# A change to a kernel

A Trainium2 kernel in raw Bass. Each change is traced through the code before it is run; then its result is given, and at the end why.

## The inputs

From the reference program:

~~~python
D_MODEL = 1024
BATCH = 1
SEQ = 512
DEPTH = 1
D_MIX = D_MODEL
CONV_CH = D_MIX // 2
CONV_GROUPS = 8
CONV_K = 3
ATT_HEADS = 8
ATT_W = D_MIX - CONV_CH
HEAD_DIM = ATT_W // ATT_HEADS
Q_BLOCK = 128
PROJ_COLS = 3 * CONV_CH + 3 * ATT_W + ATT_HEADS
PEER_HEADS = 8
N_KEYS = 128
N_EXPERTS = N_KEYS * N_KEYS
PEER_TOPK = 16
D_KEY = 256
TOKEN_CHUNK = 128
EPS = 1e-6
kernel_name = "hymba_conv_fox_peer_adaln_block"
_drawn_inputs = setup_inputs
def setup_inputs(seed: int = 0) -> dict:
    key = jax.random.key(seed)
    ks = jax.random.split(key, 17)
    nrm = jax.random.normal
    f32 = jnp.float32
    return {
        "x": nrm(ks[0], (BATCH, SEQ, D_MODEL), f32),
        "c": nrm(ks[1], (BATCH, D_MODEL), f32),
        "w_ada": nrm(ks[2], (DEPTH, D_MODEL, 6 * D_MODEL), f32) * (0.5 * D_MODEL ** -0.5),
        "b_ada": 0.01 * nrm(ks[3], (DEPTH, 6 * D_MODEL), f32),
        "norm1_g": 1.0 + 0.02 * nrm(ks[4], (DEPTH, D_MODEL), f32),
        "w_in": nrm(ks[5], (DEPTH, D_MODEL, PROJ_COLS), f32) * D_MODEL ** -0.5,
        "b_fgate": jax.random.uniform(ks[6], (DEPTH, ATT_HEADS), f32, 1.0, 4.0),
        "conv_w": nrm(ks[7], (DEPTH, CONV_K, CONV_CH), f32) * CONV_K ** -0.5,
        "q_norm_g": 1.0 + 0.02 * nrm(ks[8], (DEPTH, HEAD_DIM), f32),
        "k_norm_g": 1.0 + 0.02 * nrm(ks[9], (DEPTH, HEAD_DIM), f32),
        "w_out": nrm(ks[10], (DEPTH, D_MIX, D_MODEL), f32) * D_MIX ** -0.5,
        "norm2_g": 1.0 + 0.02 * nrm(ks[11], (DEPTH, D_MODEL), f32),
        "w_peer_q": nrm(ks[12], (DEPTH, D_MODEL, PEER_HEADS * D_KEY), f32) * D_MODEL ** -0.5,
        "sub_keys_1": nrm(ks[13], (DEPTH, N_KEYS, D_KEY // 2), f32) * (D_KEY // 2) ** -0.5,
        "sub_keys_2": nrm(ks[14], (DEPTH, N_KEYS, D_KEY // 2), f32) * (D_KEY // 2) ** -0.5,
        "expert_u": nrm(ks[15], (DEPTH, N_EXPERTS, D_MODEL), f32) * D_MODEL ** -0.5,
        "expert_v": nrm(ks[16], (DEPTH, N_EXPERTS, D_MODEL), f32) * 0.5,
    }
def setup_inputs(seed=0):
    import zlib
    import numpy as np
    out = dict(_drawn_inputs(seed))
    spreads = {}
    factors = {'b_ada': 3.659,
     'norm1_g': 4.715,
     'q_norm_g': 64.0,
     'k_norm_g': 64.0,
     'norm2_g': 39.632,
     'b_fgate': 16.799}
    for name, (base, spread) in spreads.items():
        noise = np.random.default_rng([zlib.crc32(name.encode()), seed]).standard_normal(out[name].shape)
        drawn = base * np.exp(spread * noise) if base else spread * noise
        out[name] = __import__('jax').numpy.asarray(drawn.astype(out[name].dtype))
    for name, factor in factors.items():
        out[name] = (out[name] * factor).astype(out[name].dtype)
    return out
~~~

## The kernel

This version passes the check below. Parts that the changes do not touch are left out, as marked.

~~~python
from contextlib import ExitStack
import concourse.bass as bass
from concourse import mybir
F32 = mybir.dt.float32
F32R = mybir.dt.float32r
BF16 = mybir.dt.bfloat16
U32 = mybir.dt.uint32
ALU = mybir.AluOpType
ACT = mybir.ActivationFunctionType
AX = mybir.AxisListType
P = 128
D = 1024
T = 512
DK = D // P
TT = T // P
HEADS = 8
HD = 64
CT = 4
TOPK = 16
NK = 128
# ... lines 21 to 24 left out
RING = 4
LINE = 1024
AREA = 107 * 1024 + 256
C_V, C_Q, C_CONV, C_OUT, C_PEER, C_U, C_E = 0, 4, 12, 24, 32, 48, 176
ADA = 48
LATE_PARTS = (2, 4, 5, 3)
HEAD_TILES = (2, 2, 4, 2, 2, 4, 2, 2)
OUT_TILES = (2, 2, 2, 2, 2, 1, 1, 0)
ADA_RING = 2
ADA_SUMMED = (7, 8)
# ... lines 35 to 50 stand in the diff
        def sem(name):
            return ctx.enter_context(nc.semaphore(name))
        mod = sb("mod", [P, ADA], F32)
        stat = sb("stat", [P, 2, 4, TT], F32)
        gs = sb("gs", [P, 2, DK], F32)
        ident = sb("ident", [P, P], F32)
        ones = sb("ones", [P, P], F32)
        head_ones = sb("head_ones", [P, P], F32)
        keys = sb("keys", [P, 2, NK], F32)
        iota_key = sb("iota_key", [P, NK], F32)
        identb = sb("identb", [P, P], BF16)
        maskb = sb("maskb", [P, P], BF16)
        raw = sb("raw", [P, RING, D], F32)
        whi = sb("whi", [P, RING, D], F32R)
        wlo = sb("wlo", [P, RING, D], F32R)
        xt = sb("xt", [P, DK, T], F32)
# ... lines 67 to 77 left out
        def at(name, kib, shape, dt):
            n = 4 if dt != BF16 else 2
            for d in shape[1:]:
                n *= d
            assert area + kib * 1024 + n <= area + AREA, (name, area, kib, n)
            return nc.alloc_sbuf_tensor_at(name, shape, dt, offset=int(area + kib * 1024))
# ... lines 84 to 127 left out
        top_i = at("top_i", 34, [P, TT, 2 * PH, TOPK], U32)
        picked = at("picked", 8, [P, 3, T], F32)
        slots = at("slots", 14, [P, 2, T], F32)
        gate_hi = at("gate_hi", 18, [P, T], F32R)
        gate_lo = at("gate_lo", 20, [P, T], F32R)
# ... lines 133 to 135 left out
        slot_of = at("slot_of", 86, [P, TOPK, PH * TOPK], BF16)
        index_of = at("index_of", 96, [P, 2, TOPK, PH], BF16)
        best = at("best", 97, [P, PH, TOPK], F32)
        pos = at("pos", 97.5, [P, PH * TOPK], U32)
        pos_ab = at("pos_ab", 98, [P, 2, PH * TOPK], U32)
        pos_of = at("pos_of", 99, [P, 2, PH * TOPK], BF16)
        esum = at("esum", 100, [P, 2, TT * PH], F32)
        gout = at("gout", 0, [P, RING, T], F32)
# ... lines 144 to 154 stand in the diff
        hi_ready = sem("hi_ready")
        lo_ready = sem("lo_ready")
        chunk_used = sem("chunk_used")
        small_in = sem("small_in")
        x_in = sem("x_in")
        wfg_in = sem("wfg_in")
        keys_in = sem("keys_in")
        consts = sem("consts")
# ... lines 163 to 224 left out
        slots_taken = sem("slots_taken")
        gate_hi_ready = sem("gate_hi_ready")
        gelu_done = sem("gelu_done")
        gelu_stored = [sem(f"gelu_stored{s}") for s in range(RING)]
        onehot_ready = sem("onehot_ready")
        scat_done = sem("scat_done")
        scat_hi_taken = sem("scat_hi_taken")
        scat_added = sem("scat_added")
        gate_stored = [sem(f"gate_stored{b}") for b in range(2)]
        gate_in = [sem(f"gate_in{b}") for b in range(2)]
        gin_in = [sem(f"gin_in{s}") for s in range(RING)]
# ... lines 236 to 241 stand in the diff
        QK_BANKS = (0, 1, 2, 7)
        def sh(part, k):
            return mod[:, part * DK + k:part * DK + k + 1]
        before, twice = 2, (2, 5)
        def step_chunks(h):
            first = before + h + sum(h > k for k in twice)
            return [first] + ([first + 1] if h in twice else [])
        def chunks_to_take(h):
            return [before - 1] if h == 0 else step_chunks(h - 1)
        def head_tiles(h):
            return range(sum(HEAD_TILES[:h]), sum(HEAD_TILES[:h + 1]))
        def out_tiles(j):
            first = sum(HEAD_TILES) + sum(OUT_TILES[:j])
            return range(first, first + OUT_TILES[j])
        def lo_parts(n, k):
            if n == 0 and k < DK // 2:
                return alo_first_ready, k + 1
            return alo_ready, n * DK + k + 1 - DK // 2
        def conv_bank(n):
            return (6, 5)[n] if n < before else n % 2
        def conv_taken(n):
            return ((cgate_ready, z_ready, yconv_ready)[n % 3], n // 3 + 1)
        def groups_after(m):
# ... lines 265 to 274 stand in the diff
            def load(c, slot, lo_before):
                if lo_before is not None:
                    sp.wait_ge(lo_ready, lo_before)
                sp.dma_start(raw[:, slot, :], w_front[c]).then_inc(raw_loaded[slot], 16)
            def load_front(c):
                load(c, c % RING, c - RING + 1 if c >= RING else None)
            sp.dma_start(sm[:, :], small).then_inc(small_in, 16)
            sp.dma_start(xt[:, :, :], x_t).then_inc(x_in, 16)
            def ada_rows(k, part):
                return w_ada[k * P:(k + 1) * P, part * D:(part + 1) * D]
            for half in range(2):
                for k in range(DK):
                    rows = w_ada[k * P:(k + 1) * P, 0:2 * D].rearrange("p (s c) -> p s c", s=2)
                    sp.dma_start(ada1[:, half * DK + k, :].rearrange("p (s c) -> p s c", s=2),
                                 rows[:, :, half * D // 2:(half + 1) * D // 2]).then_inc(ada1_in[half * DK + k], 16)
# ... lines 290 to 295 left out
            sp.wait_ge(ada1_summed, 2)
            sp.dma_start(wfg[:, :], w_fg).then_inc(wfg_in, 16)
            sp.dma_start(keys[:, :, :], sub_keys).then_inc(keys_in, 16)
            for c in range(RING, C_CONV + before + RING):
                load_front(c)
            sp.wait_ge(qk_ready, 2 * CT)
            def ada_load(a):
                if a >= ADA_RING:
                    sp.wait_ge(ada2_used, a - ADA_RING + 1)
# ... lines 305 to 316 left out
                    ada_load(a)
                load_front(C_OUT + RING + j)
            for c in range(C_OUT + RING + DK, C_U + 7):
                load_front(c)
            def u_step(e, q, s):
                load(C_U + 7 + e, (s + 3) % RING, C_U + 4 + e)
                sp.wait_ge(gelu_done, e + 3)
# ... lines 324 to 330 stand in the diff
            with sp.Fori(0, (U_C - U_B) // BODY_CHUNKS) as i:
                for m in range(BODY_CHUNKS):
                    u_step(i * BODY_CHUNKS + (U_B + m), i * (BODY_CHUNKS // RING) + (U_B + m) // RING, m % RING)
                    for j in groups_after(m):
# ... lines 335 to 347 stand in the diff
                sp.wait_ge(gelu_stored[s], 32)
                gin_load(s, s)
            for e in range(U_C, NK):
                u_step(e, e // RING, e % RING)
            for s in range(RING):
                sp.wait_ge(gelu_stored[s], 16 * (NK // RING + 1))
            def v_step(e, s, chunk=True, ahead=True, group=None):
                if chunk:
                    load(C_E + 7 + e, (s + 3) % RING, C_E + 4 + e)
                if group is not None:
                    sp.wait_ge(prod_ready, e)
                    gate_load(group, (s // GROUP + 1) % 2)
                if ahead:
                    sp.wait_ge(prod_ready, e + 1)
# ... lines 362 to 370 left out
            for j in range(DK):
                sp.wait_ge(out_ready, j + 1)
                sp.dma_start(out_t[j * P:(j + 1) * P, :], xt[:, j, :]).then_inc(stored, 16)
            sp.wait_ge(stored, 16 * DK)
        @block.gpsimd
        def _(pool):
            g = nc.gpsimd
            g.memset(ones[:, :], 1.0).then_inc(consts, 1)
            g.memset(ident[:, :], 0.0).then_inc(consts, 1)
            g.memset(identb[:, :], 0.0).then_inc(consts, 1)
            g.memset(head_ones[:, :], 0.0).then_inc(consts, 1)
            g.memset(maskb[:, :], 0.0).then_inc(consts, 1)
            g.memset(zbuf[:, 0:2], 0.0).then_inc(consts, 1)
            g.iota(iota_key[:, :], [[1, NK]], base=0, channel_multiplier=0,
                   allow_small_or_imprecise_dtypes=True).then_inc(consts, 1)
            g.iota(iota_slot[:, :], [[1, TOPK]], base=0, channel_multiplier=0,
                   allow_small_or_imprecise_dtypes=True).then_inc(consts, 1)
            pool.wait_ge(consts, 8)
            g.affine_select(out=ident[:, :], in_=ident[:, :], compare_op=ALU.not_equal, fill=1.0, base=0,
                            pattern=[[-1, P]], channel_multiplier=1).then_inc(consts, 1)
            g.affine_select(out=identb[:, :], in_=identb[:, :], compare_op=ALU.not_equal, fill=1.0, base=0,
                            pattern=[[-1, P]], channel_multiplier=1).then_inc(consts, 1)
            g.affine_select(out=maskb[:, :], in_=maskb[:, :], compare_op=ALU.is_ge, fill=MASKED, base=0,
                            pattern=[[-1, P]], channel_multiplier=1).then_inc(consts, 1)
            for b in range(P // HD):
                part = slice(b * HD, (b + 1) * HD)
                pool.wait_ge(consts, 11 + b)
                g.memset(head_ones[part, part], 1.0).then_inc(consts, 1)
            def lo_part(c, s):
                pool.wait_ge(hi_ready, c + 1)
                g.tensor_tensor(wlo[:, s, :], raw[:, s, :], whi[:, s, :].bitcast(F32), ALU.subtract)\
                 .then_inc(lo_ready, 1)
            g.memset(pick[:, :], 0.0).then_inc(consts, 1)
            pool.wait_ge(consts, 14)
            g.affine_select(out=pick[:, :].rearrange("p (h m) -> p h m", m=P),
# ... lines 406 to 411 stand in the diff
                    for k in (2 * c, 2 * c + 1):
# ... lines 413 to 421 stand in the diff
            def split(c, slot, loads, used):
                act.wait_ge(raw_loaded[slot], 16 * loads)
                if used is not None:
                    act.wait_ge(chunk_used, used)
                a.activation(whi[:, slot, :], raw[:, slot, :], ACT.Copy).then_inc(hi_ready, 1)
            def split_front(c):
                split(c, c % RING, c // RING + 1, c - RING + 1 if c >= RING else None)
            act.sem_inc(gelu_done, 2)
            act.sem_inc(scat_added, 2)
            for s in range(RING):
                act.sem_inc(gelu_stored[s], 16)
            for b in range(2):
                act.sem_inc(gate_stored[b], 16)
            act.wait_ge(small_in, 16)
            a.activation(silu[:, 0, :], sm[:, SM_C:SM_C + DK], ACT.Exp, scale=-1.0).then_inc(exp_c, 1)
            def square(out, k):
                a.activation(out, xt[:, k, :], ACT.Square).then_inc(sq_ready, 1)
            def norm_root(n, out, bank):
                act.wait_ge(ss_ready, n + 1)
                a.activation(out, ps[:, bank, :], ACT.Sqrt, bias=eps[:, :], scale=1.0 / D).then_inc(std_ready, 1)
            def modulated_hi(n, k, part):
                act.wait_ge(hraw_ready, n * DK + k + 1)
                if n == 0 and k < DK // 2:
# ... lines 445 to 449 left out
                    a.activation(ahi[:, k, :], hfull[:, k % 2, :], ACT.Copy).then_inc(ahi_ready, 1)
                    return
                a.activation(ahi[:, k, :], (hraw, hraw2)[n][:, k % 2, :], ACT.Identity, bias=sh(part, k)).then_inc(ahi_ready, 1)
# ... lines 453 to 467 left out
            a.activation(wfg_hi[:, :], wfg[:, :], ACT.Copy).then_inc(wfg_hi_ready, 1)
            act.wait_ge(consts, 13)
            a.activation(head_ones_r[:, :], head_ones[:, :], ACT.Copy).then_inc(head_ones_ready, 1)
# ... lines 471 to 473 left out
            for t in range(TT):
                a.activation(vt[:, t, :], ps[:, t, :], ACT.Copy).then_inc(v_taken, 1)
# ... lines 476 to 485 left out
            for i in range(2 * CT):
# ... lines 487 to 494 left out
                a.activation(qsq_hi[:, i % 2, :], sq[:, i % 2, :], ACT.Copy).then_inc(qsq_hi_ready, 1)
                if i >= 1:
                    head_root(i - 1)
                if i == 1:
                    act.wait_ge(neg_f_ready, 1)
                    a.activation(neg_hi[:, :], neg_f[:, :], ACT.Copy).then_inc(neg_hi_ready, 1)
            def decay_take(h):
                act.wait_ge(decay_done, h + 1)
                a.activation(decay[:, h % 2, :], ps[:, 3, :], ACT.Copy).then_inc(decay_ready, 1)
            def conv_part(n):
                act.wait_ge(chunk_used, C_CONV + n + 1)
                i = n // 3
                if n % 3 == 0:
                    if i >= 1:
                        act.wait_ge(z_ready, i)
                    a.activation(cgate[:, :], ps[:, conv_bank(n), :], ACT.Copy).then_inc(cgate_ready, 1)
                elif n % 3 == 2:
                    act.wait_ge(yconv_ready, i + 1)
                    a.activation(yhi[:, i, :], yconv[:, :], ACT.Copy).then_inc(yconv_hi, 1)
# ... lines 514 to 519 left out
            for h in range(HEADS + 1):
                if h < HEADS:
                    split_front(C_CONV + step_chunks(h)[0] + 3)
                if h >= 1:
                    for k in range(TT):
# ... lines 525 to 527 left out
                        a.activation(probs_t[k][:, :], ps[:, 4 + k % 2, k * P:T], ACT.Copy).then_inc(pt_taken, 1)
# ... lines 529 to 541 left out
                if h >= 2 and h % 2 == 0:
                    act.wait_ge(pv_done, h)
                    a.activation(yhi[:, CT + h // 2 - 1, :], ps[:, 6, :], ACT.Copy).then_inc(att_hi, 1)
# ... lines 545 to 553 left out
            def scores_take(c):
# ... lines 555 to 557 left out
                a.activation(scores[:, c % SCORE_RING, :], ps[:, 2 + c % 2, :], ACT.Copy).then_inc(scores_taken, 1)
            for c in range(2 * PH):
# ... lines 560 to 563 left out
                a.activation(pq[:, c % 2, :], ps[:, c % 2, :], ACT.Copy).then_inc(pq_taken, 1)
# ... lines 565 to 567 left out
            def u_step(e, q, s):
                split(None, (s + 3) % RING, q + (C_U // RING + 1 + (s >= 1)), e + C_U)
                act.wait_ge(chunk_used, e + (C_U + 1))
                act.wait_ge(gelu_stored[s], 16 * (q + 1))
                a.activation(gout[:, s, :], ps[:, 6 + s % 2, :], ACT.Gelu).then_inc(gelu_done, 1)
            with act.Fori(0, U_A2 // RING) as i:
                for s in range(RING):
                    u_step(i * RING + s, i, s)
            act.wait_ge(topk_done, 1)
            a.activation(picked[:, 2, :], picked[:, 2, :], ACT.Exp).then_inc(gate_exp, 1)
            for e in range(U_A2, U_B):
# ... lines 579 to 585 stand in the diff
                    a.activation(group_gates(s, half), group_sums(0, half), ACT.Copy).then_inc(scat_hi_taken, 1)
            with act.Fori(0, (U_C - U_B) // BODY_CHUNKS) as i:
                for m in range(BODY_CHUNKS):
                    u_step(i * BODY_CHUNKS + (U_B + m), i * (BODY_CHUNKS // RING) + (U_B + m) // RING, m % RING)
                    for j in groups_after(m):
                        if j % GROUP == 0:
                            act.wait_ge(gate_stored[j // GROUP % 2], 16 * (i * (BODY_GROUPS // GROUP // 2) + (j // GROUP // 2 + 1)))
                        take_scatter(i * BODY_GROUPS + j, j)
            with act.Fori(U_C // RING, NK // RING - 1) as i:
                for s in range(RING):
                    u_step(i * RING + s, i, s)
            def prod_hi(e, s, used):
                act.wait_ge(prod_ready, e + 1)
                if used:
                    act.wait_ge(chunk_used, e + (C_E - RING + 1))
                a.activation(phi[:, s % RING, :], prod[:, s % 2, :], ACT.Copy).then_inc(phi_ready, 1)
# ... lines 602 to 617 left out
        def _(dve):
# ... lines 619 to 622 left out
            dve.drain()
            v.reciprocal(silu[:, 2, :], silu[:, 1, :])
            v.tensor_scalar(gqs[:, :], sm[:, SM_GQ:SM_GQ + 1], float(HD) ** -0.5, None, ALU.mult)
            dve.drain()
            v.tensor_tensor(silu[:, 0, :], sm[:, SM_C:SM_C + DK], silu[:, 2, :], ALU.mult).then_inc(silu_ready, 1)
            def add_square(k):
# ... lines 629 to 631 left out
                else:
                    dve.drain()
                    v.tensor_tensor(sqsum[:, :], sqsum[:, :], sq2[:, k % 2, :], ALU.add).then_inc(sq_added, 1)
# ... lines 635 to 637 left out
            def make_hraw(n, k):
# ... lines 639 to 642 left out
                v.scalar_tensor_tensor((hraw, hraw2)[n][:, k % 2, :], xt[:, k, :], gs[:, n, k:k + 1],
                                       (rstd, rstd2)[n][:, :],
                                       ALU.mult, ALU.mult).then_inc(hraw_ready, 1)
            def make_alo(n, k, part):
                dve.wait_ge(ahi_ready, n * DK + k + 1)
                v.scalar_tensor_tensor(alo[:, k, :], (hraw, hraw2)[n][:, k % 2, :], sh(part, k),
                                       ahi[:, k, :].bitcast(F32),
                                       ALU.add, ALU.subtract).then_inc(alo_ready, 1)
# ... lines 651 to 663 left out
            def take_mod(n, done, bank=7):
                first = LATE_PARTS[n] * DK
                dve.wait_ge(adasum_done, done)
                v.tensor_tensor(mod[:, first:first + DK], ps[:, bank, first:first + DK],
                                sm[:, SM_BADA + first:SM_BADA + first + DK], ALU.add).then_inc(mod_ready, 1)
            def first_ada(half, k):
                dve.wait_ge(ada1_in[half * DK + k], 16)
                dve.drain()
                ada_term(adasum1[:, half, :, :].rearrange("p s c -> p (s c)"), k, ada1[:, half * DK + k, :],
                         ada1_summed if k == ADA_SUMMED[half] - 1 else None)
            def first_mod(half):
# ... lines 675 to 677 left out
                v.tensor_tensor(columns(mod[:, 0:2 * DK]), columns(ps[:, 7, 0:2 * DK]),
                                columns(sm[:, SM_BADA:SM_BADA + 2 * DK]), ALU.add).then_inc(mod_ready, 1)
                dve.drain()
# ... lines 681 to 683 left out
                dve.drain()
# ... lines 685 to 696 left out
            v.tensor_tensor(wfg_lo[:, :], wfg[:, :], wfg_hi[:, :].bitcast(F32), ALU.subtract).then_inc(wfg_lo_ready, 1)
            dve.wait_ge(fg_done, 1)
            v.tensor_scalar(fz[:, 0, :], ps[0:HEADS, 5, :], sm[0:HEADS, SM_BF:SM_BF + 1], None, ALU.add)
            dve.drain()
            v.tensor_scalar(fz[:, 1, :], fz[:, 0, :], -1.0, None, ALU.mult)
            v.tensor_scalar(fz[:, 5, :], fz[:, 0, :], 0.0, None, ALU.min)
            dve.drain()
# ... lines 704 to 707 left out
            dve.drain()
# ... lines 709 to 716 left out
            def head_normed(i):
                dve.drain()
                dve.wait_ge(qstd_ready, i + 1)
                v.reciprocal(rstd[:, :], std[:, i % 2, :])
                dve.drain()
                dst, g1 = (qn, gqs[:, :]) if i < CT else (kn, sm[:, SM_GK:SM_GK + 1])
                v.scalar_tensor_tensor(dst[:, i % CT, :], ps[:, QK_BANKS[i % 4], :], g1, rstd[:, :],
                                       ALU.mult, ALU.mult).then_inc(qk_ready, 1)
# ... lines 725 to 757 left out
            def ada_late(tiles):
                for a in tiles:
# ... lines 760 to 762 left out
                    dve.drain()
# ... lines 764 to 769 left out
            for h in range(HEADS + 1):
                b = h % 2
                if h < HEADS:
# ... lines 773 to 781 left out
                    dve.drain()
                    v.tensor_scalar(stat[:, b, 1, :], stat[:, b, 0, :], -1.0, None, ALU.mult).then_inc(max_ready, 1)
# ... lines 784 to 787 left out
                if h < HEADS:
                    dve.wait_ge(exp_ready, 4 * h + 4)
                    v.reciprocal(stat[:, b, 3, :], stat[:, b, 2, :])
                    dve.drain()
                    for q in range(TT):
                        last = v.tensor_scalar(probs[b][q][:, :], probs[b][q][:, :], stat[:, b, 3, q:q + 1], None,
                                               ALU.mult)
                    last.then_inc(probs_ready, 1)
# ... lines 796 to 802 left out
            dve.drain()
# ... lines 804 to 814 left out
            dve.drain()
            modulated(1, 3, 0, DK)
            take_mod(2, 4, bank=6)
            def rank_scores(c):
# ... lines 819 to 823 left out
                dve.drain()
# ... lines 825 to 828 left out
                dve.drain()
                for t in range(TT):
                    v.max(top_v[:, t, c, 8:16], rest[t])
                dve.drain()
                for t in range(TT):
                    last = v.max_index(top_i[:, t, c, 8:16], top_v[:, t, c, 8:16], rest[t])
                last.then_inc(scores_ranked, 1)
            for c in range(2 * PH):
                rank_scores(c)
            dve.drain()
            v.tensor_copy(slot_of[:, :, :], iota_slot[:, :].unsqueeze(2).to_broadcast([P, TOPK, PH * TOPK]))
            for t in range(TT):
# ... lines 841 to 844 left out
                dve.drain()
# ... lines 846 to 850 left out
                dve.drain()
# ... lines 852 to 854 left out
                dve.drain()
                for h in range(PH):
                    v.max(best[:, h, 8:16], cand_b[:, h, :])
                dve.drain()
# ... lines 859 to 862 left out
                dve.drain()
                v.tensor_scalar(pos_ab[:, 0, :], pos[:, :], 4, None, ALU.logical_shift_right)
                v.tensor_scalar(pos_ab[:, 1, :], pos[:, :], TOPK - 1, None, ALU.bitwise_and)
                dve.drain()
# ... lines 867 to 869 left out
                dve.drain()
# ... lines 871 to 873 left out
                dve.drain()
                by_slot = hit[:, :, :, :].rearrange("p k a (s h) -> p (k a) s h", h=PH)
                v.tensor_tensor(by_slot, by_slot,
                                index_of[:, :, :, :].rearrange("p k a h -> p (k a) h").unsqueeze(2)
                                .to_broadcast([P, 2 * TOPK, TOPK, PH]), ALU.mult)
                for n in (8, 4, 2):
                    dve.drain()
                    v.tensor_tensor(hit[:, :, 0:n, :], hit[:, :, 0:n, :], hit[:, :, n:2 * n, :], ALU.add)
                dve.drain()
                v.tensor_tensor(picked[:, 0:2, t * P:(t + 1) * P].rearrange("p k (h s) -> p k s h", h=PH),
                                hit[:, :, 0, :].rearrange("p k (s h) -> p k s h", h=PH),
                                hit[:, :, 1, :].rearrange("p k (s h) -> p k s h", h=PH), ALU.add)
                dve.drain()
            v.memset(esum[:, :, :], 0.0).then_inc(topk_done, 1)
            dve.wait_ge(gate_exp, 1)
            grouped = picked[:, 2, :].rearrange("p (g a) -> p g a", a=TOPK)
            v.tensor_reduce(esum[:, 0, :], grouped, AX.X, ALU.add)
            dve.drain()
            v.reciprocal(esum[:, 1, :], esum[:, 0, :])
# ... lines 893 to 903 stand in the diff
            def take_tokens(i):
                dve.drain()
                for k in range(2):
                    v.tensor_copy(tok[:, k, :], slots[:, k, bass.ts(i, taken)])
                v.tensor_copy(tok[:, 2, :], gate_hi[:, bass.ts(i, taken)].bitcast(F32))
                v.tensor_copy(tok[:, 3, :], gate_lo[:, bass.ts(i, taken)].bitcast(F32))
                dve.drain()
            def make_onehots(g, s):
                dve.wait_ge(scat_done, g * 2 + 2)
                wide = [P, TOK_GROUP, NK]
                tokens = slice(s * TOK_GROUP, (s + 1) * TOK_GROUP)
                first, second, hi, lo = (tok[:, m, tokens].unsqueeze(2).to_broadcast(wide) for m in range(4))
                key = iota_key[:, :].unsqueeze(1).to_broadcast(wide)
                same, o = same_key[:, s % 2, :, :], onehot[:, s % 2, :, :]
                v.tensor_tensor(same, key, first, ALU.is_equal)
                v.tensor_tensor(o[:, :, 0:NK], key, second, ALU.is_equal)
                dve.drain()
                v.tensor_tensor(o[:, :, NK:2 * NK], same, hi, ALU.mult)
                v.tensor_tensor(o[:, :, 2 * NK:3 * NK], same, lo, ALU.mult).then_inc(onehot_ready, 1)
            def add_lo(g, s):
                for half in range(2):
                    dve.wait_ge(scat_hi_taken, g * 2 + (half + 1))
                    v.tensor_tensor(group_gates(s, half), group_gates(s, half), group_sums(1, half), ALU.add)\
                     .then_inc(scat_added, 1)
            def scatter_steps(i, final=False):
                for s in range(TAKE_GROUPS):
                    if s + 1 < TAKE_GROUPS:
                        make_onehots(i * TAKE_GROUPS + (s + 1), s + 1)
                    elif not final:
                        take_tokens(i + 1)
                        make_onehots(i * TAKE_GROUPS + TAKE_GROUPS, 0)
# ... lines 935 to 941 stand in the diff
            def make_prod(e, q, s):
                dve.wait_ge(gin_in[s % RING], 16 * (q + 1))
                if e is not None:
                    dve.wait_ge(plo_ready, e - 1)
                t0 = s % GROUP * TOK_BLOCK
                v.tensor_tensor(prod[:, s % 2, :].rearrange("p (b t) -> p b t", t=TOK_BLOCK),
                                gin[:, s % RING, :].rearrange("p (b t) -> p b t", t=TOK_BLOCK),
                                gates[:, s // GROUP, :, t0:t0 + TOK_BLOCK], ALU.mult).then_inc(prod_ready, 1)
            def gates_landed(q8, s):
                if s % GROUP == 0:
                    dve.wait_ge(gate_in[s // GROUP], 16 * (q8 + 1))
            def prod_lo(e, s):
# ... lines 954 to 975 stand in the diff
                 .then_inc(out_ready, 1)
        @block.tensor
        def _(pe):
            mm = nc.tensor.matmul
            pe.sem_inc(scat_done, 4)
            def column(k):
                return slice(k * P, (k + 1) * P)
            def product(out, pairs):
                for n, ((shi, slo), (mhi, mlo)) in enumerate(pairs):
                    mm(out, shi, mhi, start=n == 0, stop=False)
                    mm(out, shi, mlo, start=False, stop=False)
                    last = mm(out, slo, mhi, start=False, stop=n == len(pairs) - 1)
                return last
            def weights(slot, k):
                return whi[:, slot, column(k)], wlo[:, slot, column(k)]
# ... lines 991 to 994 left out
            def project_as_ready(chunks, outs, hi, lo, waits):
                for n, (k, hi_wait, lo_wait) in enumerate(waits):
                    def lo_product(c, out):
                        last = mm(out, weights(c % RING, k)[0], lo[:, k, :], start=False, stop=n == DK - 1)
                        if n == DK - 1:
                            last.then_inc(chunk_used, 1)
                    pe.wait_ge(*(lo_wait if n else hi_wait))
                    for c, out in zip(chunks, outs):
                        if n == 0:
                            pe.wait_ge(lo_ready, c + 1)
                        wh, wl = weights(c % RING, k)
# ... lines 1006 to 1013 left out
            def modulation(total, first, bank=7):
                for k in range(total.shape[-1] // P):
                    n = first + k
                    last = mm(ps[:, bank, n:n + 1], total[:, column(k)], ones[:, 0:1], start=True, stop=True)
# ... lines 1018 to 1021 left out
            def first_modulation(half):
# ... lines 1023 to 1027 left out
                for part in range(2):
                    for m in range(DK // 2):
# ... lines 1030 to 1034 left out
                        last = mm(out, adasum1[:, half, part, column(m)], ones[:, 0:1], start=len(rest) == 0, stop=True)
                last.then_inc(ada1_done, 1)
            pe.wait_ge(consts, 13)
            for k in range(DK):
                pe.wait_ge(sq_ready, k + 1)
                last = mm(ps[:, 6, :], ones[:, :], sq[:, k % 2, :], start=k == 0, stop=k == DK - 1)
                last.then_inc(sq_summed, 1)
# ... lines 1042 to 1044 left out
            for c in range(C_V, C_Q):
                pe.wait_ge(lo_ready, c + 1)
                for half in range(2):
                    k = 2 * (c - C_V) + half
                    wh, wl = (w[:, c % RING, half * T:(half + 1) * T] for w in (whi, wlo))
# ... lines 1050 to 1056 left out
                    for t in range(TT):
                        last = mm(ps[:, t, :], alo[:, k, column(t)], wh, start=False, stop=k == DK - 1)
                last.then_inc(chunk_used, 1)
# ... lines 1060 to 1062 left out
            def head_squares(i):
# ... lines 1064 to 1066 left out
                mm(out, head_ones_r[:, :], qsq_lo[:, i % 2, :], start=False, stop=True).then_inc(qss_ready, 1)
            for i in range(2 * CT):
# ... lines 1069 to 1073 left out
                if i == 1:
                    pe.wait_ge(v_taken, TT)
# ... lines 1076 to 1078 left out
            def decay_row(h):
# ... lines 1080 to 1082 left out
                mm(ps[:, 3, :], pick_r[:, column(h)], neg_lo[:, :], start=False, stop=True).then_inc(decay_done, 1)
# ... lines 1084 to 1092 left out
            def probs_transposed(h, k):
# ... lines 1094 to 1096 left out
                for q in range(k, TT):
                    last = nc.tensor.transpose(ps[:, 4 + k % 2, column(q)], probs[h % 2][q][:, column(k)], ident[:, :])
                last.then_inc(pt_done, 1)
            def weighted_values(h):
# ... lines 1101 to 1104 left out
                for k in range(TT):
                    last = mm(ps[half, 6, k * P:T], vt[:, k, h * HD:(h + 1) * HD], probs_t[k][:, :],
                              start=k == 0, stop=k == TT - 1)
                last.then_inc(pv_done, 1)
# ... lines 1109 to 1155 left out
            mm(ps[:, 2, :], ones[:, :], sq2[:, (DK - 1) % 2, :], start=False, stop=True).then_inc(ss_ready, 1)
            late_modulation(2, bank=6)
            def key_scores(c):
# ... lines 1159 to 1161 left out
                for t in range(TT):
                    last = mm(ps[:, 2 + c % 2, column(t)], pq[:, c % 2, column(t)], keys[:, c % 2, :],
                              start=True, stop=True)
                last.then_inc(scores_done, 1)
# ... lines 1166 to 1180 left out
            def scatter(g, s):
                pe.wait_ge(onehot_ready, g + 1)
                for k in range(TOK_GROUP):
                    o = onehot[:, s % 2, k, :]
                    if k % 4 == 0:
                        pe.wait_ge(scat_added, g * 2 + (k // 4 + 1))
                    last = mm(ps[:, k // 2, k % 2 * 2 * NK:(k % 2 + 1) * 2 * NK], o[:, 0:NK], o[:, NK:3 * NK],
                              start=True, stop=True)
                    if k % 4 == 3:
                        last.then_inc(scat_done, 1)
            with pe.Fori(0, U_A2 // RING) as i:
                for s in range(RING):
                    u_tile(i * RING + s, s)
            for e in range(U_A2, U_B):
                u_tile(e, e)
# ... lines 1196 to 1202 stand in the diff
            with pe.Fori(0, (U_C - U_B) // BODY_CHUNKS) as i:
                for m in range(BODY_CHUNKS):
                    u_tile(i * BODY_CHUNKS + (U_B + m), m)
                    for j in groups_after(m):
                        scatter(i * BODY_GROUPS + j, j)
            with pe.Fori(U_C // RING, NK // RING) as i:
                for s in range(RING):
                    u_tile(i * RING + s, s)
            def v_tile(e, s, first=False, final=False):
                pe.wait_ge(plo_ready, e + 1)
                pe.wait_ge(lo_ready, e + (C_E + 1))
                slot = s % RING
                for j in range(DK):
# ... lines 1216 to 1229 stand in the diff
                for s in range(RING):
                    v_tile(i * RING + s, s)
            for s in range(RING):
                v_tile(NK - RING + s, s, final=s == RING - 1)
def kernel(x, c, w_ada, b_ada, norm1_g, w_in, b_fgate, conv_w, q_norm_g, k_norm_g,
           w_out, norm2_g, w_peer_q, sub_keys_1, sub_keys_2, expert_u, expert_v):
    import numpy as np
    import concourse.bacc as bacc
    from concourse.bass_utils import run_bass_kernel_spmd
    def tiles(w):
        n = w.shape[1] // P
        return w.reshape(DK, P, n, P).transpose(2, 1, 0, 3).reshape(n, P, D)
    def features(w):
        return w.reshape(-1, P).T
    half = CT * P
# ... lines 1245 to 1247 left out
    conv = np.stack([gate_c, gate_h, gate_b], axis=1).reshape(3 * CT, P, D)
    values = parts[5].reshape(CT, 2, P, half).transpose(0, 2, 1, 3).reshape(CT, P, D)
    u = expert_u[0].reshape(NK, P, DK, P).transpose(0, 3, 2, 1).reshape(NK, P, D)
# ... lines 1251 to 1272 left out
~~~

## The check

Each version is built for the chip and then run in the instruction-level simulator with its race detector on. The run must end, and the outputs must be finite and agree with the reference within bounds. A version can fail by a data race, a semaphore race, a deadlock, NaN or inf, wrong values, a read of memory that it has not written, or a refusal by the build. The simulator fills memory that was never written with NaN and refuses most reads of bytes that still belong to an earlier tile.

## Change 1, to the kernel above

~~~diff
--- before.py
+++ after.py
@@ -35,16 +35,21 @@
 TOK_GROUP = 8
 TOK_BLOCK = 32
 GROUP = 4
-U_A2, U_B, U_C = 36, 40, 120
-BODY_CHUNKS = 20
-BODY_GROUPS = 16
+DENSE = 3 * P
+FETCHED = TT - 1
+ROWS = 8
+BEHIND = 5
+U_A2, U_B, U_C = 36, 44, 116
+BODY_CHUNKS = 12
+BODY_GROUPS = 8
+GROUPS = DENSE // TOK_GROUP
 TAKE_GROUPS = 8
 SCORE_RING = 3
 SM_C, SM_BADA, SM_G1, SM_G2, SM_CW, SM_GQ, SM_GK, SM_BF = 0, 8, 56, 64, 72, 84, 85, 86
 SM_N = SM_BF + 1
 def build(nc, x_t, small, w_fg, sub_keys, w_ada, w_front, out_t):
     gelu_dram = nc.dram_tensor("gelu_spill", (NK, P, T), F32).ap()
-    gate_dram = nc.dram_tensor("gate_spill", (T // TOK_BLOCK, P, NK * TOK_BLOCK), F32).ap()
+    gate_dram = nc.dram_tensor("gate_spill", (NK // GROUP, P, DENSE // TOK_BLOCK, GROUP * TOK_BLOCK), F32).ap()
     with ExitStack() as ctx:
         def sb(name, shape, dt):
             return ctx.enter_context(nc.sbuf_tensor(name, shape, dt))
@@ -144,11 +149,20 @@
         same_key = at("same_key", 94, [P, 2, TOK_GROUP, NK], BF16)
         onehot = at("onehot", 22, [P, 2, TOK_GROUP, 3 * NK], F32R)
         gblock = at("gblock", 46, [P, 2, NK * TOK_BLOCK], F32)
-        gates = at("gates", 78, [P, 2, T // TOK_BLOCK, GROUP * TOK_BLOCK], F32)
-        gin = at("gin", 94, [P, RING, T], F32)
-        prod = at("prod", 8, [P, 2, T], F32)
-        phi = at("phi", 22, [P, RING, T], F32R)
-        plo = at("plo", 30, [P, RING, T], F32R)
+        gates = at("gates", 78, [P, 2, DENSE // TOK_BLOCK, GROUP * TOK_BLOCK], F32)
+        gin = at("gin", 94, [P, RING, DENSE], F32)
+        prod = at("prod", 8, [P, 2, DENSE], F32)
+        phi = at("phi", 22, [P, RING, DENSE], F32R)
+        plo = at("plo", 30, [P, RING, DENSE], F32R)
+        rows = at("rows", 38, [P, ROWS, D], F32)
+        acc = at("acc", 70, [P, D], F32)
+        expert = at("expert", 102, [P, 3, P], F32)
+        row_at = at("row_at", 103.5, [P, P], U32)
+        coef_at = at("coef_at", 104, [P, P], U32)
+        coef = at("coef", 104.5, [P, P], F32)
+        gate_of = at("gate_of", 105, [P, P], F32)
+        scaled = at("scaled", 105.5, [P, ROWS], F32)
+        token = sb("token", [P, 1], F32)
         ps = ctx.enter_context(nc.psum_tensor("ps", [P, 8, 512], F32))
         tok = ps[:, 5, 0:4 * TAKE_GROUPS * TOK_GROUP].rearrange("p (m n) -> p m n", m=4)
         raw_loaded = [sem(f"raw_loaded{s}") for s in range(RING)]
@@ -236,6 +250,11 @@
         prod_ready = sem("prod_ready")
         phi_ready = sem("phi_ready")
         plo_ready = sem("plo_ready")
+        token_ready = sem("token_ready")
+        places_ready = sem("places_ready")
+        row_in = [sem(f"row_in{s}") for s in range(ROWS)]
+        coef_in = [sem(f"coef_in{s}") for s in range(ROWS)]
+        row_added = sem("row_added")
         out_done = sem("out_done")
         out_ready = sem("out_ready")
         stored = sem("stored")
@@ -265,10 +284,10 @@
             return range(m * BODY_GROUPS // BODY_CHUNKS, (m + 1) * BODY_GROUPS // BODY_CHUNKS)
         def group_gates(s, half):
             t0 = s % GROUP * TOK_GROUP + half * 4
-            return gblock[:, s // GROUP % 2, :].rearrange("p (i t) -> p t i", t=TOK_BLOCK)[:, t0:t0 + 4, :]
+            return gblock[:, s // GROUP % 2, :].rearrange("p (i t) -> p i t", t=TOK_BLOCK)[:, :, t0:t0 + 4]
         def group_sums(part, half):
             both = ps[:, 2 * half:2 * half + 2, :].rearrange("p b (t n) -> p (b t) n", n=2 * NK)
-            return both[:, :, part * NK:(part + 1) * NK]
+            return both[:, :, part * NK:(part + 1) * NK].rearrange("p t n -> p n t")
         block = ctx.enter_context(nc.Block())
         @block.sync
         def _(sp):
@@ -324,7 +343,9 @@
                 sp.dma_start(gelu_dram[e], gout[:, s, :]).then_inc(gelu_stored[s], 16)
             def gate_store(b, buf):
                 sp.wait_ge(scat_added, 8 * b + 10)
-                sp.dma_start(gate_dram[b], gblock[:, buf, :]).then_inc(gate_stored[buf], 16)
+                sp.dma_start(gate_dram.rearrange("g p b n -> b p g n")[b],
+                             gblock[:, buf, :].rearrange("p (g n) -> p g n", n=GROUP * TOK_BLOCK))\
+                  .then_inc(gate_stored[buf], 16)
             with sp.Fori(0, U_B // RING) as i:
                 for s in range(RING):
                     u_step(i * RING + s, i, s)
@@ -335,13 +356,11 @@
                         if j % GROUP == GROUP - 1:
                             gate_store(i * (BODY_GROUPS // GROUP) + j // GROUP, j // GROUP % 2)
             def gin_load(e, s):
-                sp.dma_start(gin[:, s, :], gelu_dram[e]).then_inc(gin_in[s], 16)
+                sp.dma_start(gin[:, s, :], gelu_dram[e][:, 0:DENSE]).then_inc(gin_in[s], 16)
             def gate_load(g, buf):
-                sp.dma_start(gates[:, buf, :, :],
-                             gate_dram.rearrange("b p n -> p b n")[:, :, bass.ts(g, GROUP * TOK_BLOCK)])\
-                  .then_inc(gate_in[buf], 16)
+                sp.dma_start(gates[:, buf, :, :], gate_dram[g]).then_inc(gate_in[buf], 16)
             for b in range(2):
-                sp.wait_ge(gate_stored[b], 16 * (T // TOK_BLOCK // 2 + 1))
+                sp.wait_ge(gate_stored[b], 16 * (DENSE // TOK_BLOCK // 2 + 1))
             for b in range(2):
                 gate_load(b, b)
             for s in range(RING):
@@ -406,6 +425,10 @@
                             in_=pick[:, :].rearrange("p (h m) -> p h m", m=P),
                             compare_op=ALU.not_equal, fill=1.0, base=0,
                             pattern=[[-1, HEADS], [0, P]], channel_multiplier=1).then_inc(consts, 1)
+            pool.wait_ge(consts, 15)
+            g.iota(token[:, :], [[0, 1]], base=FETCHED * P, channel_multiplier=1,
+                   allow_small_or_imprecise_dtypes=True).then_inc(token_ready, 1)
+            pool.wait_ge(token_ready, 1)
             for c in range(RING):
                 lo_part(c, c)
                 if c < DK // 4:
@@ -413,9 +436,34 @@
                         pool.wait_ge(ahi_ready, k + 1)
                         g.tensor_tensor(alo[:, k, :], hfull[:, k % 2, :], ahi[:, k, :].bitcast(F32), ALU.subtract)\
                          .then_inc(alo_first_ready, 1)
-            with pool.Fori(1, (C_E + NK) // RING) as i:
+            with pool.Fori(1, C_E // RING) as i:
                 for s in range(RING):
                     lo_part(i * RING + s, s)
+            def fetch_row(n):
+                if n >= ROWS:
+                    pool.wait_ge(row_added, n - ROWS + 1)
+                g.indirect_dma_start(rows[:, n % ROWS, :], None, w_front.rearrange("c p n -> (c p) n"),
+                                     bass.IndirectOffsetOnAxis(row_at[:, n:n + 1], 0)).then_inc(row_in[n % ROWS], 16)
+            def fetch_coef(n):
+                g.indirect_dma_start(coef[:, n:n + 1], None,
+                                     gelu_dram.rearrange("e p (t o) -> (e p t) o", o=1),
+                                     bass.IndirectOffsetOnAxis(coef_at[:, n:n + 1], 0)).then_inc(coef_in[n % ROWS], 16)
+            for e in range(NK):
+                lo_part(C_E + e, e % RING)
+                if e == 0:
+                    pool.wait_ge(places_ready, 1)
+                    pool.wait_ge(scat_done, 4 + 2 * GROUPS)
+                    for b in range(2):
+                        pool.wait_ge(gate_stored[b], 16 * (DENSE // TOK_BLOCK // 2 + 1))
+                fetch_row(e)
+                if e == RING:
+                    for s in range(RING):
+                        pool.wait_ge(gelu_stored[s], 16 * (NK // RING + 1))
+                if RING <= e < ROWS:
+                    for n in (2 * (e - RING), 2 * (e - RING) + 1):
+                        fetch_coef(n)
+                elif e >= ROWS:
+                    fetch_coef(e)
         @block.scalar
         def _(act):
             a = nc.scalar
@@ -579,7 +627,7 @@
                 u_step(e, e // RING, e % RING)
                 if e == U_A2 + 1:
                     act.wait_ge(slots_done, 1)
-                    a.activation(gate_hi[:, :], ps[:, 2, :], ACT.Copy).then_inc(gate_hi_ready, 1)
+                    a.activation(gate_hi[:, 0:DENSE], ps[:, 2, 0:DENSE], ACT.Copy).then_inc(gate_hi_ready, 1)
             def take_scatter(g, s):
                 for half in range(2):
                     act.wait_ge(scat_done, g * 2 + (half + 5))
@@ -893,11 +941,21 @@
             dve.drain()
             v.tensor_tensor(grouped, grouped, esum[:, 1, :].unsqueeze(2).to_broadcast([P, TT * PH, TOPK]),
                             ALU.mult).then_inc(gates_ready, 1)
+            fetched = [picked[:, k, FETCHED * P:T] for k in range(3)]
+            dve.wait_ge(token_ready, 1)
+            v.scalar_tensor_tensor(expert[:, 0, :], fetched[0], float(NK), fetched[1], ALU.mult, ALU.add)
+            dve.drain()
+            v.tensor_scalar(expert[:, 1, :], expert[:, 0, :], float(C_E * P), None, ALU.add)
+            v.tensor_scalar(expert[:, 2, :], expert[:, 0, :], float(T), token[:, 0:1], ALU.mult, ALU.add)
+            v.tensor_copy(gate_of[:, :], fetched[2])
+            dve.drain()
+            v.tensor_copy(row_at[:, :], expert[:, 1, :])
+            v.tensor_copy(coef_at[:, :], expert[:, 2, :]).then_inc(places_ready, 1)
             dve.wait_ge(slots_done, 1)
             for k in range(2):
-                v.tensor_copy(slots[:, k, :], ps[:, k, :]).then_inc(slots_taken, 1)
+                v.tensor_copy(slots[:, k, 0:DENSE], ps[:, k, 0:DENSE]).then_inc(slots_taken, 1)
             dve.wait_ge(gate_hi_ready, 1)
-            v.tensor_tensor(gate_lo[:, :], ps[:, 2, :], gate_hi[:, :].bitcast(F32), ALU.subtract)\
+            v.tensor_tensor(gate_lo[:, 0:DENSE], ps[:, 2, 0:DENSE], gate_hi[:, 0:DENSE].bitcast(F32), ALU.subtract)\
              .then_inc(slots_taken, 1)
             dve.drain()
             taken = TAKE_GROUPS * TOK_GROUP
@@ -935,7 +993,7 @@
                     add_lo(i * TAKE_GROUPS + s, s)
             take_tokens(0)
             make_onehots(0, 0)
-            takes = T // TOK_GROUP // TAKE_GROUPS
+            takes = GROUPS // TAKE_GROUPS
             with dve.Fori(0, takes - 1) as i:
                 scatter_steps(i)
             scatter_steps(takes - 1, final=True)
@@ -954,22 +1012,45 @@
                 dve.wait_ge(phi_ready, e + 1)
                 v.tensor_tensor(plo[:, s % RING, :], prod[:, s % 2, :], phi[:, s % RING, :].bitcast(F32),
                                 ALU.subtract).then_inc(plo_ready, 1)
-            dve.wait_ge(scat_done, 4 + 2 * (T // TOK_GROUP))
+            def add_row(n, q, s):
+                dve.wait_ge(row_in[s], 16 * (q + 1))
+                dve.wait_ge(coef_in[s], 16 * (q + 1))
+                column = slice(n, n + 1) if isinstance(n, int) else bass.ds(n, 1)
+                v.tensor_tensor(scaled[:, s:s + 1], coef[:, column], gate_of[:, column], ALU.mult)
+                dve.drain()
+                if isinstance(n, int) and n == 0:
+                    v.tensor_scalar(acc[:, :], rows[:, s, :], scaled[:, s:s + 1], None, ALU.mult).then_inc(row_added, 1)
+                else:
+                    v.scalar_tensor_tensor(acc[:, :], rows[:, s, :], scaled[:, s:s + 1], acc[:, :],
+                                           ALU.mult, ALU.add).then_inc(row_added, 1)
+            def last_rows(s):
+                done = NK - 8 - BEHIND + s + max(0, s - (8 - BEHIND))
+                return range(done, done + (1 if s < 8 - BEHIND else 2))
+            dve.wait_ge(scat_done, 4 + 2 * GROUPS)
             for e in range(2):
                 gates_landed(0, e)
                 make_prod(None, 0, e)
-            with dve.Fori(0, NK // 8 - 1) as i:
+            for e in range(8):
+                prod_lo(e, e)
+                gates_landed((e + 2) // 8, (e + 2) % 8)
+                make_prod(e + 2, (e + 2) // RING, (e + 2) % 8)
+                if e >= BEHIND:
+                    add_row(e - BEHIND, 0, e - BEHIND)
+            with dve.Fori(1, NK // 8 - 1) as i:
                 for s in range(8):
                     prod_lo(i * 8 + s, s)
                     n = s + 2
                     gates_landed(i + n // 8, n % 8)
                     make_prod(i * 8 + n, i * 2 + n // RING, n % 8)
+                    add_row(i * 8 + (s - BEHIND), i + (s - BEHIND) // 8, (s - BEHIND) % 8)
             for s in range(8):
                 e = NK - 8 + s
                 prod_lo(e, s)
                 if e + 2 < NK:
                     gates_landed((e + 2) // 8, (e + 2) % 8)
                     make_prod(e + 2, (e + 2) // RING, (e + 2) % 8)
+                for n in last_rows(s):
+                    add_row(n, n // 8, n % 8)
             for j in range(DK):
                 dve.wait_ge(out_done, j + 1)
                 v.scalar_tensor_tensor(xt[:, j, :], ps[:, j, :], sh(5, j), xt[:, j, :], ALU.mult, ALU.add)\
@@ -1196,7 +1277,7 @@
                 if e == U_A2:
                     pe.wait_ge(gates_ready, 1)
                     for k in range(3):
-                        for t in range(TT):
+                        for t in range(FETCHED):
                             last = nc.tensor.transpose(ps[:, k, column(t)], picked[:, k, column(t)], ident[:, :])
                     last.then_inc(slots_done, 1)
             pe.wait_ge(slots_taken, 3)
@@ -1216,14 +1297,16 @@
                     wh, wl = weights(slot, j)
                     if first and j == 6:
                         pe.wait_ge(gelu_done, NK + 2)
-                    mm(ps[:, j, :], wh, phi[:, slot, :], start=first, stop=False)
-                    mm(ps[:, j, :], wh, plo[:, slot, :], start=False, stop=False)
-                    last = mm(ps[:, j, :], wl, phi[:, slot, :], start=False, stop=final)
+                    out = ps[:, j, 0:DENSE]
+                    mm(out, wh, phi[:, slot, :], start=first, stop=False)
+                    mm(out, wh, plo[:, slot, :], start=False, stop=False)
+                    last = mm(out, wl, phi[:, slot, :], start=False, stop=final)
                     if final:
-                        last.then_inc(out_done, 1)
+                        pe.wait_ge(row_added, NK)
+                        nc.tensor.transpose(ps[:, j, DENSE:T], acc[:, column(j)], ident[:, :]).then_inc(out_done, 1)
                 if not final:
                     last.then_inc(chunk_used, 1)
-            pe.wait_ge(scat_added, 2 + 2 * (T // TOK_GROUP))
+            pe.wait_ge(scat_added, 2 + 2 * GROUPS)
             for e in range(RING):
                 v_tile(e, e, first=e == 0)
             with pe.Fori(1, NK // RING - 1) as i:
~~~

### Trace

1. Hunks in order.
- Constants: DENSE=384, FETCHED=3, ROWS=8, BEHIND=5, `U_B, U_C` = 44, 116, body 12 chunks and 8 groups, GROUPS=48; `gate_dram` becomes [32, P, 12, 128].
- Tiles: `gates`, `gin`, `prod`, `phi`, `plo` shrink to 384 tokens; new `rows`, `acc`, `expert`, `row_at`, `coef_at`, `coef`, `gate_of`, `scaled`, `token`.
- Semaphores: 19 more.
- Views `group_gates`/`group_sums` are ordered key then token; the SP stores and loads are reshaped.
- Pool: iota `token`, `lo_part` loop split, 128 row fetches and 128 coefficient fetches.
- ACT: `gate_hi` narrowed.
- DVE: index arithmetic, `add_row`, peeled first 8 steps.
- PE: three token tiles transposed, V products 384 wide, final transpose of `acc` into columns 384:512.

2. Scatter schedule. (116-44)/12 = 6 trips of 8 groups = 48. `groups_after` gives m=0 none, m=1 group 0, m=2 group 1, m=11 group 7. ACT waits `gate_stored` for 16*(i*1+0+1): trip 0 needs the seed 16, trip 5 needs 96, which is five stores plus the seed. SP waits `scat_added` 8b+10: b=0 needs 10 = 2+8, b=11 needs 98 = 2+96. The end wait 16*(12//2+1)=112 is six stores plus the seed. 44, 116 and 12 are multiples of 4, so ring slots stay aligned. U coverage is 36 + 8 + 72 + 12 = 128; ACT's final U steps after its Fori are left out, and their count does not depend on `U_C`. DVE `takes` is 6, and the last token slice ends at 6*64=384. Counts agree.

3. Gate layout. `gblock` memory stays key*32+t; only iteration order changed, alike on both sides, shape [P,128,4]. The store splits it as g=key//4, n=(key%4)*32+t, giving [P,32,128] on both sides. The load takes `gate_dram[g]`, [P,12,128], and `make_prod` reads `t0 = s % GROUP * TOK_BLOCK`, [P,12,32] against 12*32=384. Every byte of the 12 blocks is written. Correct.

4. Space. `rows` 38..70, `acc` 70..74, `gates` 78..90, `gin` 94..100, `expert` 102..103.5, `row_at` to 104, `coef_at` to 104.5, `coef` to 105, `gate_of` to 105.5, `scaled` 32 bytes more; AREA is 107.25. The allocation of `area` and several `sb` tiles are left out, so the total with `token` (4 bytes per partition) cannot be formed.

5. Does `rows` overwrite live data? It overlaps `onehot` (22..46) and `gblock` (46..78). Before the first fetch Pool waits `scat_done, 4 + 2 * GROUPS` = 100, all scatter reads, and both `gate_stored` at 112, all store reads. `acc` lies in the second `gblock` buffer; its first write follows `row_in[0]`, raised by a DMA issued behind those waits. Ordered. `expert`, `row_at`, `coef_at` and `gate_of` are written after the top-k work, before `gin` arrives, and `gin` now ends at 100. Some tiles of that region are declared in left-out lines.

6. Indices. `picked[p, k, 384+n]` holds token 384+p, choice n. `expert` = first*128+second. The U chunk is `expert_u.reshape(NK, P, ...)`, so the spill is [first, second, token] and the flat index is expert*512+token with `token`=384+p. The maximum is below 2^23, exact in fp32. The row index adds 176*128, matching (c p) of `w_front`. Is `fetched[2]` read before the normalised gate lands? A `dve.drain()` stands between that product and `tensor_copy(gate_of...)`; the first new operation reads only parts 0 and 1. Another drain precedes the U32 copies. `token`: consts reaches 8+3+2+2=15 before the iota, and DVE waits `token_ready`. `prod` later overwrites `picked`, but from DVE itself behind its `dve.drain()` calls, and after the PE transposes.

7. Pool blocking. At e=0 Pool has finished chunk 176 and waits for scatter and stores. The last body chunk e=115 makes SP need `lo_ready` 52+115=167, and ACT splits chunk 166. Neither needs chunk 177, so no cycle. At e=4 Pool waits all `gelu_stored` at 528; SP `u_step(127)` needs `lo_ready` 179, chunk 178, and Pool is past 180. Chunk 180's split needs V chunk 176 used, which depends on DVE steps 0 and 1, and they add no row. Closed.

8. Rows in steady state. DVE step e adds row e-5; Pool at e needs `row_added` ≥ e-7. Step 5 needs row 0 (Pool 0) and coefficient 0 (Pool 4). Step 7 needs coefficient 2 (Pool 5). Pool 8 needs one row added, at step 5, which needs nothing after Pool 4. Pool n's `lo_part` needs chunk C_E+n-4 used, hence DVE step n-4, while row n is wanted at n+5. In the loop, i=1, s=0 gives row 3, slot (-5)%8=3, q=0, wait 16. s=5 gives row 8, slot 0, q=1, wait 32. i=14, s=7 gives row 114.

9. Last rows: s=0..2 give 115, 116, 117; s=3 gives 118,119; then pairs to 126,127. Total 128. Row 127 at step 127 needs Pool 127: chunk C_E+127 needs C_E+123 used, which needs DVE step 123; `fetch_row(127)` needs 120 rows added, complete at step 124 (row 119 at 123). No cycle.

10. Two DMAs on one semaphore? Row n+8 waits for row n's addition, and `fetch_coef(n+8)` is issued after that wait. Coefficients 0..7 use eight different semaphores. So `row_in` and `coef_in` have one DMA each in flight, as the Trainium skill's DMA page demands when it says an in-flight pair sharing a semaphore can satisfy a wait early.

11. DVE hazards. `scaled` is written, then `dve.drain()`, then read as scalar; the same drain separates consecutive writes and reads of `acc`. `scaled` is F32 [P,1] and all starts are partition 0. The U32 copies and float scalars are ordinary operands; one `tensor_scalar` mixes an immediate with `token[:, 0:1]`, about whose builder rule the printed lines say nothing. GPSIMD touches no PSUM in the new code.

12. Final PSUM. Each bank j accumulates columns 0:384, closed by `stop=final`; then PE waits `row_added, NK` and transposes `acc[:, column(j)]` into 384:512. The PSUM page of the Trainium skill says a start clears bits, not data, so the 384 finished columns survive. PE completes matmuls in program order, so `out_done` on the transpose covers both parts and DVE's full-bank read is fully written. Does the wait for 128 rows block DVE? Its last rows need neither `out_done` nor the final tile. The orientation [token, d] to [d, token] matches `xt`.

13. Weighing. No fault was found. The riskiest new access is the indirect write of `rows` over `onehot` and `gblock`, closed by the `scat_done` and `gate_stored` waits. What remains is build acceptance of the late `token` allocation and the indirect views. The version is expected to pass.

Verdict before the run: it passes the check (chance of passing: 80 in 100).

### Result

The version passed the check. It also gave the right result on a Trainium2 chip.

## Why change 1 passed

A near version failed with a data race:

~~~text
PsumBankConflict: PSUM bank conflict (core 0): PE WRITE(ps) and the earlier DVE READ(ps) both use PSUM bank 0, partitions 0-31, and nothing orders them: the earlier instruction is DVE instruction #1655 and engine PE is only synchronized with DVE instructions through #1654.
[cut]
~~~

From that version to this one:

~~~diff
--- before.py
+++ after.py
@@ -257,5 +257,4 @@
         row_added = sem("row_added")
         out_done = sem("out_done")
-        fetched_done = sem("fetched_done")
         out_ready = sem("out_ready")
         stored = sem("stored")
@@ -1055,10 +1054,6 @@
             for j in range(DK):
                 dve.wait_ge(out_done, j + 1)
-                v.scalar_tensor_tensor(xt[:, j, 0:DENSE], ps[:, j, 0:DENSE], sh(5, j), xt[:, j, 0:DENSE],
-                                       ALU.mult, ALU.add)
-            for j in range(DK):
-                dve.wait_ge(fetched_done, j + 1)
-                v.scalar_tensor_tensor(xt[:, j, DENSE:T], ps[:, j, DENSE:T], sh(5, j), xt[:, j, DENSE:T],
-                                       ALU.mult, ALU.add).then_inc(out_ready, 1)
+                v.scalar_tensor_tensor(xt[:, j, :], ps[:, j, :], sh(5, j), xt[:, j, :], ALU.mult, ALU.add)\
+                 .then_inc(out_ready, 1)
         @block.tensor
         def _(pe):
@@ -1308,5 +1303,6 @@
                     last = mm(out, wl, phi[:, slot, :], start=False, stop=final)
                     if final:
-                        last.then_inc(out_done, 1)
+                        pe.wait_ge(row_added, NK)
+                        nc.tensor.transpose(ps[:, j, DENSE:T], acc[:, column(j)], ident[:, :]).then_inc(out_done, 1)
                 if not final:
                     last.then_inc(chunk_used, 1)
@@ -1319,7 +1315,4 @@
             for s in range(RING):
                 v_tile(NK - RING + s, s, final=s == RING - 1)
-            pe.wait_ge(row_added, NK)
-            for j in range(DK):
-                nc.tensor.transpose(ps[:, j, DENSE:T], acc[:, column(j)], ident[:, :]).then_inc(fetched_done, 1)
 def kernel(x, c, w_ada, b_ada, norm1_g, w_in, b_fgate, conv_w, q_norm_g, k_norm_g,
            w_out, norm2_g, w_peer_q, sub_keys_1, sub_keys_2, expert_u, expert_v):
~~~

The change gives each output bank two PE writers: the V products into `ps[:, j, 0:DENSE]` and the transpose of `acc` into `ps[:, j, DENSE:T]`. DVE then reads the same bank. This holds because `pe.wait_ge(row_added, NK)` stands before the transpose, and `out_done` is incremented on that transpose, the last PE write to bank j. DVE's `dve.wait_ge(out_done, j + 1)` therefore comes after both writes, and PE then moves on to bank j+1.

The near version raised `out_done` on the last product and ran all transposes later, behind `row_added` alone. Its first DVE loop read `ps[:, j, 0:DENSE]` and incremented nothing that PE awaited. The message says PE knew DVE only through #1654, likely the last `add_row`, and that #1655 read bank 0, likely the j=0 `scalar_tensor_tensor`. The PE write is likely `ps[:, 0, DENSE:T]`.

The columns were disjoint, but the message names only bank 0 and partitions 0-31. The deciding rule, in the message and on the Trainium skill's PSUM page, is that accesses by two engines to one bank and quadrant need an order, whatever their columns. On silicon such an overlap is a `PSUM_COLLISION`; the near version on a chip is not run.

The trace in hindsight. The forecast was right. Step 12 decided it by placing `out_done` on the transpose, but it argued only that the data was complete and did not ask about the shared bank; step 13 ranked `rows` as riskier. Step 7 is false in "depends on DVE steps 0 and 1": tile 0 waits `plo_ready` 1, which `prod_lo(0)` in step 0 gives. Step 9 is false in "complete at step 124": 120 rows are rows 0 to 119, complete at step 123. Step 8 is false in "which needs nothing after Pool 4": `make_prod(7)` precedes `add_row` in step 5, and the spill tile it reads is loaded in `v_step(3)`, as far as the printed lines show, behind a chunk load that waits `lo_ready` 183, which Pool 6 gives. Pool 5 to 7 wait for no row, so there is no cycle. All three closures stand. Steps 2, 4 and 5 leaned on left-out lines, and step 6 on the unprinted packing of `w_front`. The pass settles, for this build and these inputs, the space for `token`, the mixed scalar operands, the indirect views and that packing.

To carry over. When a change adds a second PE write to a PSUM bank that another engine evacuates, check that the evacuation's wait follows the last PE write to that bank, or that PE waits for the read, even where the columns are disjoint.
